# A change to a kernel

A Trainium2 kernel in raw Bass. Each change is traced through the code before it is run; then its result is given, and at the end why.

## The inputs

From the reference program:

~~~python
D_MODEL = 1024
BATCH = 1
SEQ = 1024
DEPTH = 1
DEC_BATCH = 8
DEC_SEQ = 4
PAST_LEN = 8192
PAGE_SIZE = 128
D_CONV = D_MODEL // 2
D_POOL = D_MODEL - D_CONV
D_MIX = D_CONV + D_POOL
CONV_WIDTH = 31
CONV_CTX = CONV_WIDTH - 1
CONV_HEADS = 8
POOL_WINDOWS = (2, 4, 8, 16)
N_POOL_GROUPS = len(POOL_WINDOWS)
POOL_GROUP = D_POOL // N_POOL_GROUPS
POOL_CTX = max(POOL_WINDOWS) - 1
N_MEM = 256
X_HEADS = 4
X_HEAD_DIM = D_MODEL // X_HEADS
D_FF = 4 * D_MODEL
LN_EPS = 1e-5
DN_ALPHA = (2.0 * DEPTH) ** 0.25
DN_BETA = (8.0 * DEPTH) ** -0.25
kernel_name = "hybrid_conv_pool_xattn_decoder_step"
_drawn_inputs = setup_inputs
def setup_inputs(seed: int = 0) -> dict:
    key = jax.random.key(seed)
    ks = iter(jax.random.split(key, 40))
    nrm = lambda shape, scale: jax.random.normal(next(ks), shape, jnp.float32) * scale
    d_in = 2 * D_CONV + D_POOL
    return {
        "x_prompt": nrm((BATCH, SEQ, D_MODEL), 1.0),
        "x_sample": nrm((DEC_BATCH, DEC_SEQ, D_MODEL), 1.0),
        "mem_prompt": nrm((BATCH, N_MEM, D_MODEL), 1.0),
        "cache_mem_k": nrm((DEPTH, DEC_BATCH, N_MEM, X_HEADS, X_HEAD_DIM), 1.0),
        "cache_mem_v": nrm((DEPTH, DEC_BATCH, N_MEM, X_HEADS, X_HEAD_DIM), DN_BETA),
        "state_conv": nrm((DEPTH, DEC_BATCH, CONV_CTX, D_CONV), 0.5),
        "state_pool": nrm((DEPTH, DEC_BATCH, POOL_CTX, D_POOL), 1.0),
        "w_in": nrm((DEPTH, D_MODEL, d_in), D_MODEL ** -0.5),
        "b_in": nrm((DEPTH, d_in), 0.02),
        "conv_w": nrm((DEPTH, CONV_WIDTH, D_CONV), CONV_WIDTH ** -0.5),
        "conv_b": nrm((DEPTH, D_CONV), 0.02),
        "gn_g": 1.0 + nrm((DEPTH, D_CONV), 0.02),
        "gn_b": nrm((DEPTH, D_CONV), 0.02),
        "pool_w": nrm((DEPTH, N_POOL_GROUPS, POOL_GROUP, POOL_GROUP), POOL_GROUP ** -0.5),
        "pool_scale": 1.0 + nrm((DEPTH, D_POOL), 0.1),
        "w_out": nrm((DEPTH, D_MIX, D_MODEL), D_MIX ** -0.5 * DN_BETA),
        "ln1_g": 1.0 + nrm((DEPTH, D_MODEL), 0.02),
        "ln1_b": nrm((DEPTH, D_MODEL), 0.02),
        "xq_w": nrm((DEPTH, D_MODEL, D_MODEL), D_MODEL ** -0.5),
        "xk_w": nrm((DEPTH, D_MODEL, D_MODEL), D_MODEL ** -0.5),
        "xv_w": nrm((DEPTH, D_MODEL, D_MODEL), D_MODEL ** -0.5 * DN_BETA),
        "xo_w": nrm((DEPTH, D_MODEL, D_MODEL), D_MODEL ** -0.5 * DN_BETA),
        "ln2_g": 1.0 + nrm((DEPTH, D_MODEL), 0.02),
        "ln2_b": nrm((DEPTH, D_MODEL), 0.02),
        "w1": nrm((DEPTH, D_MODEL, D_FF), D_MODEL ** -0.5),
        "b1": nrm((DEPTH, D_FF), 0.02),
        "w2": nrm((DEPTH, D_FF, D_MODEL), D_FF ** -0.5 * DN_BETA),
        "b2": nrm((DEPTH, D_MODEL), 0.02),
        "ln3_g": 1.0 + nrm((DEPTH, D_MODEL), 0.02),
        "ln3_b": nrm((DEPTH, D_MODEL), 0.02),
    }
def setup_inputs(seed=0):
    import zlib
    import numpy as np
    out = dict(_drawn_inputs(seed))
    spreads = {}
    factors = {'b_in': 2.689,
     'conv_b': 6.293,
     'gn_g': 21.4,
     'gn_b': 22.128,
     'ln1_g': 2.729,
     'ln1_b': 2.741,
     'ln2_g': 2.706,
     'ln2_b': 2.747,
     'b1': 4.62,
     'b2': 18.826,
     'ln3_g': 7.581,
     'ln3_b': 8.015,
     'pool_scale': 3.84}
    for name, (base, spread) in spreads.items():
        noise = np.random.default_rng([zlib.crc32(name.encode()), seed]).standard_normal(out[name].shape)
        drawn = base * np.exp(spread * noise) if base else spread * noise
        out[name] = __import__('jax').numpy.asarray(drawn.astype(out[name].dtype))
    for name, factor in factors.items():
        out[name] = (out[name] * factor).astype(out[name].dtype)
    return out
~~~

## The kernel

This version passes the check below. Parts that the changes do not touch are left out, as marked.

~~~python
from contextlib import ExitStack
import concourse.bass as bass
from concourse import mybir
P = 128
D = 1024
NB = D // P
TP = 1024
SB, ST = 8, 4
TS = SB * ST
T = TP + TS
D_CONV = 512
CB = D_CONV // P
PB = 4
# ... lines 14 to 16 left out
PCTX = 15
NMEM = 256
HEADS = 4
FF = 4096
FFG = 4
GB = FF // P // FFG
ALPHA = 2.0 ** 0.25
SCALE = 256.0 ** -0.5
EPS = 1e-5
CHUNKS = ((0, 384), (384, 768), (768, 1056))
TILES = tuple(128 * t for t in range(8)) + (T - P,)
NT = len(TILES)
SLAB = NB * P
EXT = TP + CTX
DEXT = ST + CTX
PEXT = TP + PCTX
DPEXT = ST + PCTX
BLK = 2 * T
S_K, S_A, S_P0, S_V, S_P2, S_E1, S_E2, S_XQ, S_XO, S_FF = 0, 8, 16, 18, 26, 28, 32, 36, 44, 52
NSLAB = S_FF + FFG * 2 * GB
# ... lines 37 to 46 left out
SIX = {b: 1 for b in range(6)}
LN_MEAN = {6: 2, 7: 1}
def times(n, banks):
    return {b: n * k for b, k in banks.items()}
LINEAR = (times(4, SIX), (2, 5))
ONE_BANK = ({0: 4, 3: 4}, (0, 3))
ONE_PAIR = (SIX, (2, 5))
# ... lines 54 to 66 stand in the diff
    FREED[_name], FILLED[_name] = dict(_n), dict(_f)
    for _b, _k in _uses.items():
        _n[_b] += _k
        _f[_b] += 0 if _b in _silent else _k
def decoder_step(nc, xT, memT, slabs, pool_w, params, consts, conv_state, pool_state, dec_kv,
# ... lines 72 to 78 left out
    O_XH = BASE
    O_XL = O_XH + NB * T * 4
    O_Q = O_XL + NB * T * 4
    O_W = O_Q + NB * BLK * 4
# ... lines 83 to 86 left out
    O_SMALL = O_CON + NCONST * 4
    def at(name, shape, dt, offset):
        return nc.alloc_sbuf_tensor_at(name, shape, dt, offset=offset)
    xh = at("x_high", [P, NB, T], f32r, O_XH)
    xl = at("x_low", [P, NB, T], f32r, O_XL)
    xf = at("x_full", [P, NB, T], f32, O_XL)
# ... lines 93 to 97 left out
    wh = at("w_high", [P, 2, SLAB], f32r, O_W + 2 * SLAB * 4)
    wl = at("w_low", [P, 2, SLAB], f32r, O_W + 4 * SLAB * 4)
# ... lines 100 to 102 left out
    vh = at("v_high", [P, 2, D], f32r, O_KV + 16384)
    vl = at("v_low", [P, 2, D], f32r, O_KV + 24576)
    vf = at("v_full", [P, 2, D], f32, O_KV + 24576)
    s = at("scratch", [P, 4, T], f32, O_S)
    prob = at("prob", [P, 2, HEADS * NMEM], f32, O_S)
    pth = at("prob_t_high", [P, 2, 4, 2 * P], f32r, O_S + 8192)
    ptl = at("prob_t_low", [P, 2, 4, 2 * P], f32r, O_XH)
    qz = at("dec_q", [P, NB, SB, HEADS * ST], f32, O_XH + 2 * T * 4)
    dkv = at("dec_kv", [P, RING, D], f32, O_XH + 3 * T * 4)
    dprob = at("dec_prob", [HEADS * ST, SB, NMEM], f32, O_S)
# ... lines 113 to 119 stand in the diff
    par = at("params", [P, NPAR], f32, O_PAR)
    con = at("consts", [P, NCONST], f32, O_CON)
    small = at("small", [P, 80], f32, O_SMALL)
    ones = at("ones", [P, 1], f32, O_SMALL + 320)
    poolw = qf[:, CB - 1, BLK - PB * P:BLK]
    inv128, inv64, ident = con[:, 0:P], con[:, P:2 * P], con[:, 2 * P:3 * P]
    def col(name, i=0, n=1):
        c = COLS[name] + i
        return par[:, c:c + n] if isinstance(c, int) else par[:, bass.ds(c, n)]
    ps = [ctx.enter_context(nc.psum_tensor(f"bank{b}", [P, 512], f32)) for b in range(8)]
    sems = {}
    def sem(name):
        if name not in sems:
            sems[name] = ctx.enter_context(nc.semaphore(name))
        return sems[name]
    full = [sem(f"bank_full{b}") for b in range(8)]
    free = [sem(f"bank_free{b}") for b in range(8)]
    split_done, used = sem("split_done"), sem("slab_used")
    class Own:
        def __init__(self, eng, name):
            self.eng, self.sem, self.n = eng, sem(name), 0
        def done(self, ins):
            ins.then_inc(self.sem, 1)
            self.n += 1
            return self.n
        def wait(self, n=None):
            self.eng.wait_ge(self.sem, self.n if n is None else n)
        def link(self, ins):
            self.done(ins)
            self.wait()
# ... lines 150 to 155 left out
    def over_blocks(ap, n=NB):
        return ap.unsqueeze(1).broadcast_to([P, n, ap.shape[-1]])
    def slab_arrived(eng, stage, n, p, c, i, last=2):
        b = 3 * p + c
        if c == last:
            eng.wait_ge(used, n + 1)
        else:
            eng.wait_ge(full[b], FILLED[stage][b] + i + 1)
        return b
# ... lines 165 to 167 left out
    def _(sp):
        def load(n, p):
            sp.dma_start(raw[:, p, :], slabs[bass.ds(n, 1)].rearrange("a p n -> p (a n)")).then_inc(sem(f"raw_in{p}"), 16)
        load(0, 0)
        load(1, 1)
        with sp.Fori(1, (S_XO + 4) // 2) as i:
            for p in range(2):
                sp.wait_ge(split_done, 2 * i + p - 1)
                load(2 * i + p, p)
        sp.wait_ge(sem("x_restored"), 2 * NB)
        for n in range(4 * SB):
            if n >= RING:
                sp.wait_ge(sem("dec_used"), n - RING + 1)
            sp.dma_start(dkv[:, n % RING, :], dec_kv[n]).then_inc(sem(f"dec_in{n % RING}"), 16)
        with sp.Fori((S_XO + 4) // 2, NSLAB // 2) as i:
            for p in range(2):
# ... lines 184 to 190 stand in the diff
        sp.wait_ge(sem("v_out"), 16)
        sp.wait_ge(sem("conv_out"), 32 * CB)
        for g in range(PB):
            sp.wait_ge(sem(f"pool_out{g}"), 32)
    @block.gpsimd
    def _(pool):
        high_done = sem("high_done")
        one = ones[:].broadcast_to([P, SLAB])
        pool.memset(ones[:], 1.0).then_inc(sem("one_set"), 1)
        pool.wait_ge(sem("one_set"), 1)
        def split(n, p, turn):
            pool.wait_ge(sem(f"raw_in{p}"), 16 * (turn + 1))
            if not (isinstance(n, int) and n < 2):
                pool.wait_ge(used, n - 1)
                pool.sem_inc(sem("slot_turned"), 1)
            pool.tensor_tensor(wh[:, p, :], raw[:, p, :], one, ALU.mult).then_inc(high_done, 1)
            pool.wait_ge(high_done, n + 1)
            pool.tensor_tensor(wl[:, p, :], raw[:, p, :], wh[:, p, :].bitcast(f32), ALU.subtract).then_inc(split_done, 1)
        def splits(lo, hi):
            with pool.Fori(lo // 2, hi // 2) as i:
                for p in range(2):
                    split(2 * i + p, p, i)
# ... lines 213 to 218 left out
        pool.memset(qf[:, CB:CB + 2, 0:PCTX], 0.0).then_inc(sem("pad_done"), 1)
        splits(2, 10)
        for i in range(CB):
            split(10 + 2 * i, 0, 5 + i)
            for b in range(6):
                pool.wait_ge(free[b], FREED["A"][b] + i + 1)
            pool.tensor_tensor(qf[:, i, CTX:EXT], s[:, 3, 0:TP], s[:, 2, 0:TP], ALU.mult).then_inc(sem("u_done"), 1)
            pool.tensor_tensor(conv_dec(i)[:, :, CTX:DEXT], by_request(s[:, 3, TP:T]), by_request(s[:, 2, TP:T]),
                               ALU.mult).then_inc(sem("u_done"), 1)
            split(11 + 2 * i, 1, 5 + i)
        splits(18, 28)
        pool.memset(qf[:, CB + 2:CB + 4, 0:PCTX], 0.0).then_inc(sem("pad_done"), 1)
        pool.wait_ge(used, S_E1)
        restore(0)
        restore(1)
        split(28, 0, 14)
# ... lines 235 to 241 stand in the diff
        pool.wait_ge(sem("x_restored"), NB + 3)
        pool.memset(qz[:], 0.0).then_inc(sem("dec_q_zero"), 1)
        pool.wait_ge(sem("dec_q_zero"), 1)
        pool.wait_ge(sem("q_low"), 24)
        for h in range(HEADS):
# ... lines 247 to 253 stand in the diff
            if not (isinstance(n, int) and n == 0):
                pe.wait_ge(free[b], n)
        def product(out, w_high, w_low, x_high, x_low, first, last):
# ... lines 257 to 274 stand in the diff
            return q[:, k, 0, a:z], q[:, k, 1, a:z]
        def mem_parts(k, a, z):
            return mem[:, 0, k, a:z], mem[:, 1, k, a:z]
        def pairs(stage, n0, lo, hi, parts, chunks=CHUNKS, ready=None):
            with pe.Fori(lo, hi) as i:
                for p in range(2):
                    slab(stage, n0 + 2 * i + p, p, i, parts, chunks, ready)
        def first_pair(stage, n0, parts, chunks=CHUNKS, ready=None):
            for p in range(2):
                slab(stage, n0 + p, p, 0, parts, chunks, ready if p == 0 else None)
# ... lines 285 to 294 left out
        with pe.Fori(0, 4) as i:
            for p in range(2):
                pe.wait_ge(split_done, S_V + 2 * i + p + 1)
                for mt in range(2):
# ... lines 299 to 302 left out
                    for k in range(4):
                        w = slice(k * 256, (k + 1) * 256)
                        last = product(ps[b][:, 0:256], mem[:, 0, 4 * p + k, m], mem[:, 1, 4 * p + k, m],
                                       wh[:, p, w], wl[:, p, w], p == 0 and k == 0, p == 1 and k == 3)
                    if mt == 1:
                        last.then_inc(used, 1)
                    elif p == 1:
                        last.then_inc(full[b], 1)
        first_pair("P2", S_P2, x_parts)
        pe.wait_ge(sem("pool_w_in"), 16)
        for g in range(PB):
            pe.wait_ge(sem("delta_done"), 2 * (g + 1))
            for c, (a, z) in enumerate(CHUNKS):
                b = 3 * (g % 2) + c
                take(b, FREED["PM"][b] + g // 2)
                w = poolw[:, g * P:(g + 1) * P]
                zp = min(z, TP)
                last = pe.matmul(ps[b][:, 0:zp - a], w, qf[:, CB + g, PCTX + a:PCTX + zp], start=True, stop=True)
# ... lines 321 to 341 stand in the diff
                o = TILES[t] - CHUNKS[c][0]
                last = pe.transpose(ps[bank][:, o:o + P], tiles[:, t, :], ident)
            last.then_inc(full[bank], 1)
        for i in range(CB):
            pe.wait_ge(sem("conv_kept"), i + 1)
            for c, (a, z) in enumerate(CHUNKS):
                b = 3 * (i % 2) + c
                take(b, FREED["GM"][b] + i // 2)
                pe.matmul(ps[b][:, 0:z - a], inv64, qf[:, i, a:z], start=True, stop=True).then_inc(full[b], 1)
        take(6, FREED["GS"][6])
        for i in range(CB):
            pe.wait_ge(sem("gn_sq"), i + 1)
            for t, t0 in enumerate(TILES):
                o = (i * NT + t) * 2
                last = pe.matmul(ps[6][:, o:o + 2], qf[:, i, T + t0:T + t0 + P], col("half", 0, 2), start=True, stop=True)
        last.then_inc(full[6], 1)
        for i in range(CB):
# ... lines 359 to 392 stand in the diff
                b = 2 * (t % 2) + h // 2
                if h % 2 == 0:
                    take(b, FREED["ATT"][b] + t // 2)
                o = (h % 2) * NMEM
                for k in range(2):
                    f = 2 * h + k
                    tok = slice(t * P, (t + 1) * P)
                    last = product(ps[b][:, o:o + NMEM], q[:, f, 0, tok], q[:, f, 1, tok], kh[:, f, :], kl[:, f, :],
                                   k == 0, k == 1)
                if h % 2 == 1:
                    last.then_inc(full[b], 1)
        def prob_transposes(i, hh):
            for t in range(2):
# ... lines 406 to 408 left out
                for j in range(4):
                    m = (4 * hh + j) * P
                    last = pe.transpose(ps[b][:, j * P:(j + 1) * P], prob[:, t, m:m + P], ident)
                last.then_inc(full[b], 1)
        def values(i, hh):
            pe.wait_ge(sem("prob_t_low"), 2 * (2 * i + hh) + 2)
            for f in range(4):
# ... lines 416 to 418 left out
                for mt in range(2):
                    w = slice((4 * hh + f) * P, (4 * hh + f + 1) * P)
                    j = 2 * (f // 2) + mt
                    last = product(ps[b][:, (f % 2) * 2 * P:(f % 2 + 1) * 2 * P], vh[:, mt, w], vl[:, mt, w],
# ... lines 423 to 438 left out
        ROWS = HEADS * ST
# ... lines 440 to 442 left out
        def dec_scores(n):
            b = n % 4
            take(b, FREED["DEC"][b] + n // 4)
            for k in range(2):
                keys = dec_chunk(2 * n + k)
                for f in range(4):
                    last = pe.matmul(ps[b][0:ROWS, 0:NMEM], qz[:, 4 * k + f, n, :], keys[:, f * NMEM:(f + 1) * NMEM],
                                     start=(k == 0 and f == 0), stop=(k == 1 and f == 3))
                last.then_inc(sem("dec_used"), 1)
        def dec_transposes(n):
# ... lines 453 to 455 left out
            for mt in range(2):
                last = pe.transpose(ps[b][:, mt * ROWS:(mt + 1) * ROWS], dprob[:, n, mt * P:(mt + 1) * P],
                                    ident[0:ROWS, 0:ROWS])
            last.then_inc(sem("dec_pt_full"), 1)
        def dec_values(n):
# ... lines 461 to 464 left out
            for mt in range(2):
                vals = dec_chunk(2 * SB + 2 * n + mt)
                for j in range(2):
                    last = pe.matmul(ps[b + j][0:ROWS, :], dpt[:, n, mt, :], vals[:, j * 512:(j + 1) * 512],
                                     start=(mt == 0), stop=(mt == 1))
                last.then_inc(sem("dec_used"), 1)
        def dec_pick(n):
            pe.wait_ge(sem("dec_o"), 2 * (n + 1))
            for f in range(NB):
                h = f // 2
                last = pe.matmul(ps[2][:, f * TS + n * ST:f * TS + (n + 1) * ST], dout[:, n % 2, f * P:(f + 1) * P],
                                 ident[0:ROWS, h * ST:(h + 1) * ST], start=True, stop=True)
            last.then_inc(sem("dec_picked"), 1)
# ... lines 478 to 485 left out
        take(2, FREED["DEC"][2] + 2)
        for n in range(1, SB):
            dec_values(n)
            dec_pick(n - 1)
# ... lines 490 to 502 stand in the diff
                    pe.wait_ge(sem("hidden_low"), 24 * g + 21)
# ... lines 504 to 514 stand in the diff
        def load(out, in_, name):
            act.dma_start(out, in_).then_inc(sem(name), 16)
        load(memf[:, 1], memT, "mem_in")
        load(par[:], params, "const_in")
        load(con[:], consts, "const_in")
        for b in range(NB):
            load(xf[:, b, :], xT[:, b, :], f"x_in{b}")
        for i in range(CB):
# ... lines 523 to 527 left out
        act.copy(mem[:, 0], memf[:, 1]).then_inc(sem("mem_high"), 1)
# ... lines 529 to 533 left out
            act.copy(xh[:, j, :], xf[:, j, :]).then_inc(sem("x_high"), 1)
# ... lines 535 to 555 left out
        def pool_inputs(stage, n0, g0):
            for p in range(2):
                g = g0 + p
                for c, (a, z) in enumerate(CHUNKS):
                    b = slab_arrived(act, stage, n0 + p, p, c, 0)
                    zp = min(z, TP)
                    ins = act.activation(qf[:, CB + g, PCTX + a:PCTX + zp], ps[b][:, 0:zp - a], ACT.Identity,
                                         bias=col("b_in", 2 * CB + g))
                    if z > TP:
                        own.done(ins)
                        ins = act.activation(pool_dec(g)[:, :, PCTX:DPEXT], by_request(ps[b][:, zp - a:z - a]),
# ... lines 567 to 608 left out
            act.wait_ge(sem("gn_d"), 3 * (i + 1))
# ... lines 610 to 613 left out
        for i in range(CB):
            if i == 3:
                act.wait_ge(full[2], FILLED["GT"][2] + 1)
            src = small[:, 18 * i:18 * (i + 1)].rearrange("p (t g) -> p t g", g=2)
            for g in range(2):
                ins = act.copy(spread[:, i % 3, :, 64 * g:64 * (g + 1)],
# ... lines 620 to 622 left out
                else:
                    own.wait()
                    ins.then_inc(sem("gn_spread_half"), 1)
                    act.wait_ge(sem("gn_spread_half"), i + 1)
                    act.sem_inc(sem("gn_spread"), 1)
        for i in range(CB):
            act.wait_ge(sem("gn_n"), 3 * (i + 1))
            act.activation(qf[:, i, T:2 * T], qf[:, i, 0:T], ACT.Silu, scale=col("gn_g", i), bias=col("gn_b", i))\
                .then_inc(sem("gn_out"), 1)
            act.wait_ge(sem("gn_out"), i + 1)
            act.copy(q[:, i, 0, :], qf[:, i, T:2 * T]).then_inc(sem("mix_high"), 1)
        def ln(n, scr):
            for c, (a, z) in enumerate(CHUNKS):
# ... lines 636 to 658 stand in the diff
                    b = slab_arrived(act, "XQ", S_XQ + 2 * i + p, p, c, i)
                    act.copy(q[:, bass.ds(2 * i + p, 1), 0, a:z], ps[b][:, 0:z - a].unsqueeze(1)).then_inc(sem("q_high"), 1)
        def prob_exp(t):
            act.wait_ge(sem("neg_max"), t + 1)
            for h in range(HEADS):
                b = 2 * (t % 2) + h // 2
                if t >= 2 and h == 0:
                    f = 4 + t % 2
                    act.wait_ge(full[f], FILLED["ATT"][f] + 2 * (t // 2))
                ins = act.activation(prob[:, t % 2, h * NMEM:(h + 1) * NMEM], ps[b][:, (h % 2) * NMEM:(h % 2 + 1) * NMEM],
                                     ACT.Exp, bias=small[:, 8 * (t % 2) + h:8 * (t % 2) + h + 1], scale=SCALE,
                                     accum_out=small[:, 16 + 8 * (t % 2) + h:16 + 8 * (t % 2) + h + 1])
                ins.then_inc(sem("exp_done"), 1)
                if h % 2:
                    act.wait_ge(sem("exp_done"), 4 * t + h + 1)
                    act.sem_inc(free[b], 1)
# ... lines 675 to 706 left out
        def dec_out(n):
# ... lines 708 to 711 left out
            for j in range(2):
                act.copy(dout[:, n % 2, j * 512:(j + 1) * 512], ps[b + j][0:R, :]).then_inc(sem("dec_o"), 1)
            act.wait_ge(sem("dec_o"), 2 * (n + 1))
            for j in range(2):
                act.sem_inc(free[b + j], 1)
        for n in range(SB):
            act.wait_ge(sem("dec_max"), n + 1)
            act.activation(dprob[:, n, :], ps[n % 4][0:R, 0:NMEM], ACT.Exp, bias=small[0:R, 48 + n:49 + n], scale=SCALE,
                           accum_out=small[0:R, 56 + n:57 + n]).then_inc(free[n % 4], 1)
# ... lines 721 to 723 left out
        dec_out(0)
        dec_prob_t(SB - 1)
        for n in range(1, SB):
            dec_out(n)
# ... lines 728 to 734 stand in the diff
                for p in range(2):
                    j = 2 * i + p
                    for c, (a, z) in enumerate(CHUNKS):
                        done = 24 * g + 3 * j + c
                        b = slab_arrived(act, stage, n0 + j, p, c, i)
                        if done >= 6:
                            act.wait_ge(sem("square"), done - 5)
                        act.activation(relu[:, p, a:z], ps[b][:, 0:z - a], ACT.Relu, bias=col("b1", GB * g + j))\
                            .then_inc(free[b], 1)
                        act.wait_ge(sem("square"), done + 1)
                        act.copy(q[:, j, 0, a:z], qf[:, j, T + a:T + z]).then_inc(sem("hidden_high"), 1)
        ln(3, s3)
    @block.vector
    def _(dve):
        own = Own(dve, "dve_own")
        stt, tt, ts = dve.scalar_tensor_tensor, dve.tensor_tensor, dve.tensor_scalar
# ... lines 751 to 753 left out
            dve.wait_ge(sem("x_high"), j + 1)
# ... lines 755 to 779 left out
        def window(g):
# ... lines 781 to 783 left out
            src, sdec = qf[:, CB + g, 0:PEXT], pool_dec(g)
# ... lines 785 to 823 left out
                .then_inc(sem("mix_low"), 1)
        e1 = Own(dve, "e1_sum")
        for j in range(NB):
# ... lines 827 to 829 left out
            m, turn = j % 2, j // 2
# ... lines 831 to 837 left out
        for i in range(CB):
# ... lines 839 to 842 left out
            for c in range(3):
                b = 3 * (i % 2) + c
                dve.wait_ge(free[b], FREED["GM"][b] + i // 2 + 1)
                dve.sem_inc(sem("gn_d"), 1)
        dve.wait_ge(free[6], FREED["GS"][6] + 1)
        dve.reciprocal(small[:, 0:72], small[:, 0:72]).then_inc(sem("gn_rstd"), 1)
        for i in range(CB):
            for c, (a, z) in enumerate(CHUNKS):
                b = 3 * (i % 2) + c
                dve.wait_ge(full[b], FILLED["GT"][b] + i // 2 + 1)
                tt(qf[:, i, a:z], qf[:, i, a:z], ps[b][:, 0:z - a], ALU.mult).then_inc(free[b], 1)
            for c in range(3):
                b = 3 * (i % 2) + c
                dve.wait_ge(free[b], FREED["GT"][b] + i // 2 + 1)
                dve.sem_inc(sem("gn_n"), 1)
        for i in range(CB):
# ... lines 859 to 923 stand in the diff
                    b = 3 * p + c
                    dve.wait_ge(sem("q_high"), 6 * i + 3 * p + c + 1)
                    f = bass.ds(2 * i + p, 1)
                    tt(q[:, f, 1, a:z], ps[b][:, 0:z - a].unsqueeze(1), q[:, f, 0, a:z].bitcast(f32), ALU.subtract)\
                        .then_inc(free[b], 1)
        for b in range(6):
            dve.wait_ge(free[b], FREED["XQ"][b] + 4)
        dve.sem_inc(sem("q_low"), 24)
        def neg_max(t, bank0, heads):
# ... lines 933 to 936 left out
            own.wait()
            ts(small[:, o:o + heads], small[:, o:o + heads], -SCALE, None, ALU.mult).then_inc(sem("neg_max"), 1)
# ... lines 939 to 990 left out
        def dec_max(n):
# ... lines 992 to 994 left out
            ts(c, c, -SCALE, None, ALU.mult).then_inc(sem("dec_max"), 1)
        def dec_norm(n):
            b = n % 4
            dve.wait_ge(free[b], FREED["DEC"][b] + n // 4 + 1)
            own.link(dve.reciprocal(small[0:R, 64 + n:65 + n], small[0:R, 56 + n:57 + n]))
            ts(dprob[:, n, :], dprob[:, n, :], small[0:R, 64 + n:65 + n], None, ALU.mult).then_inc(sem("dec_prob"), 1)
# ... lines 1001 to 1003 left out
                dec_norm(n - 1)
        dec_norm(SB - 1)
        dve.wait_ge(sem("o_high"), 17)
        tt(q[:, :, 1, TP:T], ps[2][:, 0:NMEM].rearrange("p (f n) -> p f n", n=TS), q[:, :, 0, TP:T].bitcast(f32),
# ... lines 1008 to 1032 stand in the diff
                p = j % 2
                for c, (a, z) in enumerate(CHUNKS):
                    done = 24 * g + 3 * j + c
                    dve.wait_ge(free[3 * p + c], FREED[f"W1{g}"][3 * p + c] + j // 2 + 1)
                    full_part = qf[:, j, T + a:T + z]
                    tt(full_part, relu[:, p, a:z], relu[:, p, a:z], ALU.mult).then_inc(sem("square"), 1)
                    dve.wait_ge(sem("hidden_high"), done + 1)
                    tt(q[:, j, 1, a:z], full_part, q[:, j, 0, a:z].bitcast(f32), ALU.subtract).then_inc(sem("hidden_low"), 1)
                if g == 0:
                    own.link(ts(acc[:, j, :], xh[:, j, :].bitcast(f32), ALPHA, col("b2", j), ALU.mult, ALU.add))
                    own.link(stt(acc[:, j, :], xl[:, j, :].bitcast(f32), ALPHA, acc[:, j, :], ALU.mult, ALU.add))
            if g < FFG - 1:
                for j in range(NB):
                    p, i = j % 2, j // 2
                    for c, (a, z) in enumerate(CHUNKS):
                        b = slab_arrived(dve, f"W2{g}", n0 + GB + j, p, c, i)
                        tt(acc[:, j, a:z], acc[:, j, a:z], ps[b][:, 0:z - a], ALU.add).then_inc(free[b], 1)
# ... lines 1050 to 1057 stand in the diff
           ln1_g, ln1_b, xq_w, xk_w, xv_w, xo_w, ln2_g, ln2_b, w1, b1, w2, b2, ln3_g, ln3_b):
    import numpy as np
    import concourse.bacc as bacc
    from concourse import mybir as mb
    from concourse.bass_utils import run_bass_kernel_spmd as run
# ... lines 1063 to 1120 left out
~~~

## The check

Each version is built for the chip and then run in the instruction-level simulator with its race detector on. The run must end, and the outputs must be finite and agree with the reference within bounds. A version can fail by a data race, a semaphore race, a deadlock, NaN or inf, wrong values, a read of memory that it has not written, or a refusal by the build. The simulator fills memory that was never written with NaN and refuses most reads of bytes that still belong to an earlier tile.

## Change 1, to the kernel above

~~~diff
--- before.py
+++ after.py
@@ -54,13 +54,13 @@
 HALVES = (times(4, SIX), (5,))
 STAGES = [("K", *ONE_BANK), ("A", *LINEAR), ("P0", *ONE_PAIR), ("V", {0: 4, 3: 4}, (3,)), ("P2", *ONE_PAIR),
           ("PM", times(2, SIX), ()), ("E1", *HALVES), ("GM", times(2, SIX), ()), ("GS", {6: 1}, ()),
-          ("GT", times(2, SIX), ()), ("E2", *HALVES), ("C1", LN_MEAN, ()), ("S1", {6: 1}, ()), ("T1", SIX, ()),
+          ("GT", times(2, SIX), ()), ("E2", *HALVES), ("C1", LN_MEAN, ()), ("T1", SIX, ()),
           ("XQ", *LINEAR), ("ATT", {0: 4, 1: 4, 2: 4, 3: 4, 4: 8, 5: 8, 6: 8, 7: 8}, ()),
-          ("DEC", {0: 6, 1: 6, 2: 3, 3: 2, 4: 4, 5: 4, 6: 4, 7: 4}, tuple(range(8))), ("XO", *LINEAR), ("C2", LN_MEAN, ()), ("S2", {6: 1}, ()),
+          ("DEC", {0: 6, 1: 6, 2: 3, 3: 2, 4: 4, 5: 4, 6: 4, 7: 4}, tuple(range(8))), ("XO", *LINEAR), ("C2", LN_MEAN, ()),
           ("T2", SIX, ())]
 for _g in range(FFG):
     STAGES += [(f"W1{_g}", *LINEAR), (f"W2{_g}", *LINEAR)]
-STAGES += [("C3", LN_MEAN, ()), ("S3", {6: 1}, ()), ("T3", SIX, ())]
+STAGES += [("C3", LN_MEAN, ()), ("T3", SIX, ())]
 FREED, FILLED = {}, {}
 _n, _f = {b: 0 for b in range(8)}, {b: 0 for b in range(8)}
 for _name, _uses, _silent in STAGES:
@@ -113,7 +113,6 @@
     dpt = at("dec_prob_t", [P, SB, 2, HEADS * ST], f32, O_S + 8192)
     dout = at("dec_out", [HEADS * ST, 2, D], f32, O_XH)
     spread = at("gn_spread", [P, 3, NT, P], f32, O_S)
-    lnspread = at("ln_spread", [P, 2, NT, P], f32, O_Q)
     acc = at("ffn_sum", [P, NB, T], f32, O_KV)
     relu = at("relu", [P, 2, T], f32, O_KV + NB * T * 4)
     s3 = at("ln3_scratch", [P, 4, T], f32, O_XH)
@@ -184,7 +183,7 @@
                 sp.wait_ge(split_done, 2 * i + p - 1)
                 load(2 * i + p, p)
         for c, (a, z) in enumerate(CHUNKS):
-            sp.wait_ge(sem("y_ready"), c + 1)
+            sp.wait_ge(sem("x_norm"), NB * (6 + c + 1))
             sp.dma_start(yT[:, :, a:z], xf[:, :, a:z]).then_inc(sem("y_out"), 16)
         sp.wait_ge(sem("y_out"), 48)
         sp.wait_ge(sem("k_out"), 16)
@@ -235,7 +234,17 @@
         split(29, 1, 14)
         for b in range(2, NB):
             restore(b)
-        splits(30, 46)
+        splits(30, 38)
+        def ln_low(n):
+            for c, (a, z) in enumerate(CHUNKS):
+                for j in range(NB):
+                    pool.wait_ge(sem("x_norm_high"), NB * (3 * (n - 1) + c) + j + 1)
+                    pool.tensor_tensor(xl[:, j, a:z], xf[:, j, a:z], xh[:, j, a:z].bitcast(f32), ALU.subtract)\
+                        .then_inc(sem("x_norm_low"), 1)
+        pool.wait_ge(free[7], FREED["E2"][7])
+        pool.memset(inv64, 1.0 / D).then_inc(sem("inv_d_set"), 1)
+        ln_low(1)
+        splits(38, 46)
         pool.wait_ge(used, S_XQ + 8)
         for b in range(NB):
             restore(b)
@@ -247,7 +256,9 @@
             part = [q[:, 2 * h:2 * h + 2, j, TP:T].bitcast(f32).rearrange("p f (n t) -> p f n t", n=SB) for j in range(2)]
             pool.tensor_tensor(qz[:, 2 * h:2 * h + 2, :, h * ST:(h + 1) * ST], part[0], part[1], ALU.add)\
                 .then_inc(sem("dec_q"), 1)
-        splits(46, NSLAB)
+        splits(46, S_FF + 2)
+        ln_low(2)
+        splits(S_FF + 2, NSLAB)
     @block.tensor
     def _(pe):
         def take(b, n):
@@ -257,18 +268,32 @@
             pe.matmul(out, w_high, x_high, start=first, stop=False)
             pe.matmul(out, w_high, x_low, start=False, stop=False)
             return pe.matmul(out, w_low, x_high, start=False, stop=last)
-        def slab(stage, n, p, i, parts, chunks=CHUNKS, ready=None):
+        def slab_chunk(stage, p, c, i, parts, a, z, ready, signal):
+            b = 3 * p + c
+            take(b, FREED[stage][b] + i)
+            for k in range(NB):
+                if ready:
+                    ready(c, k)
+                w = slice(k * P, (k + 1) * P)
+                high, low = parts(k, a, z)
+                last = product(ps[b][:, 0:z - a], wh[:, p, w], wl[:, p, w], high, low, k == 0, k == NB - 1)
+            last.then_inc(signal, 1)
+        def slab(stage, n, p, i, parts, chunks=CHUNKS, ready=None, after=None):
             pe.wait_ge(split_done, n + 1)
             for c, (a, z) in enumerate(chunks):
-                b = 3 * p + c
-                take(b, FREED[stage][b] + i)
-                for k in range(NB):
-                    if ready:
-                        ready(c, k)
-                    w = slice(k * P, (k + 1) * P)
-                    high, low = parts(k, a, z)
-                    last = product(ps[b][:, 0:z - a], wh[:, p, w], wl[:, p, w], high, low, k == 0, k == NB - 1)
-                last.then_inc(used if c == len(chunks) - 1 else full[b], 1)
+                slab_chunk(stage, p, c, i, parts, a, z, ready, used if c == len(chunks) - 1 else full[3 * p + c])
+                if after:
+                    after(c)
+        def pair_by_chunks(stage, n0, ready):
+            for c, (a, z) in enumerate(CHUNKS):
+                for p in range(2):
+                    if c == 0:
+                        pe.wait_ge(split_done, n0 + p + 1)
+                    slab_chunk(stage, p, c, 0, x_parts, a, z, ready if p == 0 else None, used if c == 2 else full[3 * p + c])
+        def last_pair(stage, n0, parts, n):
+            slab(stage, n0, 0, 3, parts)
+            slab(stage, n0 + 1, 1, 3, parts, after=lambda c: ln_stats(n, c - 1) if c else None)
+            ln_stats(n, 2)
         def x_parts(k, a, z):
             return xh[:, k, a:z], xl[:, k, a:z]
         def q_parts(k, a, z):
@@ -321,21 +346,22 @@
                 if z > TP:
                     last = pe.matmul(ps[b][:, zp - a:z - a], w, pool_dec(g)[:, :, PCTX:DPEXT], start=True, stop=True)
                 last.then_inc(full[b], 1)
-        def half(stage, n0, k0):
-            with pe.Fori(0, 2) as i:
-                for p in range(2):
-                    pe.wait_ge(split_done, n0 + 2 * i + p + 1)
-                    for m in range(2):
-                        for c, (a, z) in enumerate(CHUNKS):
-                            b = 3 * m + c
-                            take(b, FREED[stage][b] + 2 * i + p)
-                            for k in range(4):
-                                w = slice((m * 4 + k) * P, (m * 4 + k + 1) * P)
-                                last = product(ps[b][:, 0:z - a], wh[:, p, w], wl[:, p, w],
-                                               *q_parts(k0 + k, a, z), k == 0, k == 3)
-                            last.then_inc(used if b == 5 else full[b], 1)
+        def half_slab(stage, n, p, turn, k0, after=None):
+            pe.wait_ge(split_done, n + 1)
+            for m in range(2):
+                for c, (a, z) in enumerate(CHUNKS):
+                    b = 3 * m + c
+                    take(b, FREED[stage][b] + turn)
+                    for k in range(4):
+                        w = slice((m * 4 + k) * P, (m * 4 + k + 1) * P)
+                        last = product(ps[b][:, 0:z - a], wh[:, p, w], wl[:, p, w], *q_parts(k0 + k, a, z), k == 0, k == 3)
+                    last.then_inc(used if b == 5 else full[b], 1)
+                    if after and m == 1:
+                        after(c)
         pe.wait_ge(sem("mix_low"), PB)
-        half("E1", S_E1, CB)
+        with pe.Fori(0, 2) as i:
+            for p in range(2):
+                half_slab("E1", S_E1 + 2 * i + p, p, 2 * i + p, CB)
         def spread_back(stage, bank, i, c, tiles):
             take(bank, FREED[stage][bank] + i)
             for t in range(3 * c, min(3 * c + 3, NT)):
@@ -359,34 +385,36 @@
             pe.wait_ge(sem("gn_spread"), i + 1)
             for c in range(3):
                 spread_back("GT", 3 * (i % 2) + c, i // 2, c, spread[:, i % 3])
-        pe.wait_ge(sem("mix_low"), PB + CB)
-        half("E2", S_E2, 0)
-        def ln_first_mean(n, x0):
+        def ln_pivot(n):
+            pe.wait_ge(sem("ln_y"), n)
             for c, (a, z) in enumerate(CHUNKS):
                 b = 6 + c % 2
                 take(b, FREED[f"C{n}"][b] + c // 2)
-                pe.matmul(ps[b][:, 0:z - a], inv128, x0(a, z), start=True, stop=True).then_inc(full[b], 1)
-        def ln_stats(n, sums, squares):
-            pe.wait_ge(sem("ln_sums"), n)
-            take(6, FREED[f"S{n}"][6])
-            for j, src in enumerate((sums, squares)):
-                for t, t0 in enumerate(TILES):
-                    last = pe.matmul(ps[6][:, j * NT + t:j * NT + t + 1], src[:, t0:t0 + P], col("inv_d"),
-                                     start=True, stop=True)
-            last.then_inc(full[6], 1)
-            pe.wait_ge(sem("ln_spread"), 2 * n)
-            for c in range(3):
-                for j in range(2):
-                    spread_back(f"T{n}", 3 * j + c, 0, c, lnspread[:, j])
-        pe.wait_ge(sem("ln_y"), 8)
-        ln_first_mean(1, lambda a, z: xf[:, 0, a:z])
-        ln_stats(1, s[:, 0, :], s[:, 1, :])
+                pe.matmul(ps[b][:, 0:z - a], inv128, xf[:, 0, a:z], start=True, stop=True).then_inc(full[b], 1)
+        def ln_stats(n, c):
+            a, z = CHUNKS[c]
+            src = s3 if n == 3 else s
+            pe.wait_ge(sem("inv_d_set"), 1)
+            pe.wait_ge(sem("ln_d7"), 3 * (n - 1) + c + 1)
+            take(c, FREED[f"T{n}"][c])
+            pe.matmul(ps[c][:, 0:z - a], inv64, src[:, 0, a:z], start=True, stop=False)
+            pe.matmul(ps[c][:, 0:z - a], inv64, xf[:, NB - 1, a:z], start=False, stop=True).then_inc(full[c], 1)
+            pe.wait_ge(sem("ln_sq7"), 3 * (n - 1) + c + 1)
+            take(3 + c, FREED[f"T{n}"][3 + c])
+            pe.matmul(ps[3 + c][:, 0:z - a], inv64, src[:, 1, a:z], start=True, stop=False)
+            pe.matmul(ps[3 + c][:, 0:z - a], inv64, src[:, 3, a:z], start=False, stop=True).then_inc(full[3 + c], 1)
+        pe.wait_ge(sem("mix_low"), PB + CB)
+        half_slab("E2", S_E2, 0, 0, 0)
+        ln_pivot(1)
+        half_slab("E2", S_E2 + 1, 1, 1, 0)
+        half_slab("E2", S_E2 + 2, 0, 2, 0)
+        half_slab("E2", S_E2 + 3, 1, 3, 0, after=lambda c: ln_stats(1, c - 1) if c else None)
+        ln_stats(1, 2)
         def x_normed(n):
             def ready(c, k):
-                if k == 0:
-                    pe.wait_ge(sem("x_norm_low"), 3 * (n - 1) + c + 1)
+                pe.wait_ge(sem("x_norm_low"), NB * (3 * (n - 1) + c) + k + 1)
             return ready
-        first_pair("XQ", S_XQ, x_parts, ready=x_normed(1))
+        pair_by_chunks("XQ", S_XQ, x_normed(1))
         pairs("XQ", S_XQ, 1, 4, x_parts)
         def scores(t):
             for h in range(HEADS):
@@ -490,13 +518,15 @@
         dec_pick(SB - 1)
         pe.wait_ge(sem("o_low"), 2 * 8 + 1)
         first_pair("XO", S_XO, q_parts)
-        pe.wait_ge(sem("ln_y"), 9)
-        ln_first_mean(2, lambda a, z: xf[:, 0, a:z])
-        pairs("XO", S_XO, 1, 4, q_parts)
-        ln_stats(2, s[:, 0, :], s[:, 1, :])
+        ln_pivot(2)
+        pairs("XO", S_XO, 1, 3, q_parts)
+        last_pair("XO", S_XO + 6, q_parts, 2)
         for g in range(FFG):
             n0 = S_FF + g * 2 * GB
-            first_pair(f"W1{g}", n0, x_parts, ready=x_normed(2) if g == 0 else None)
+            if g == 0:
+                pair_by_chunks("W10", n0, x_normed(2))
+            else:
+                first_pair(f"W1{g}", n0, x_parts)
             pairs(f"W1{g}", n0, 1, 4, x_parts)
             def hidden_ready(c, k, g=g):
                 if k == 0:
@@ -504,11 +534,12 @@
                 if k == NB - 1:
                     pe.wait_ge(sem("hidden_low"), 24 * g + 21 + c + 1)
             first_pair(f"W2{g}", n0 + GB, q_parts, ready=hidden_ready)
-            if g == FFG - 1:
-                pe.wait_ge(sem("ln_y"), 10)
-                ln_first_mean(3, lambda a, z: xf[:, 0, a:z])
-            pairs(f"W2{g}", n0 + GB, 1, 4, q_parts)
-        ln_stats(3, s3[:, 0, :], s3[:, 1, :])
+            if g < FFG - 1:
+                pairs(f"W2{g}", n0 + GB, 1, 4, q_parts)
+            else:
+                ln_pivot(3)
+                pairs(f"W2{g}", n0 + GB, 1, 3, q_parts)
+                last_pair(f"W2{g}", n0 + GB + 6, q_parts, 3)
     @block.scalar
     def _(act):
         own = Own(act, "act_own")
@@ -636,23 +667,47 @@
                 b = 6 + c % 2
                 act.wait_ge(full[b], FILLED[f"C{n}"][b] + c // 2 + 1)
                 act.copy(scr[:, 2, a:z], ps[b][:, 0:z - a]).then_inc(free[b], 1)
-            for j in range(NB):
-                act.wait_ge(sem("ln_d"), NB * (n - 1) + j + 1)
+            for j in range(NB - 1):
+                act.wait_ge(sem("ln_d"), (NB - 1) * (n - 1) + j + 1)
                 if j:
-                    act.wait_ge(sem("ln_sq_used"), NB * (n - 1) + j)
+                    act.wait_ge(sem("ln_sq_used"), (NB - 1) * (n - 1) + j)
                 act.activation(scr[:, 3, :], xf[:, j, :], ACT.Square).then_inc(sem("ln_sq"), 1)
-            act.wait_ge(sem("ln_var"), n)
-            act.activation(small[:, 0:NT], small[:, 32:32 + NT], ACT.Sqrt, bias=col("eps")).then_inc(sem("ln_std"), 1)
-            act.wait_ge(sem("ln_e"), n)
-            for j in range(2):
-                act.copy(lnspread[:, j], small[:, 16 * j + 48:16 * j + 48 + NT].unsqueeze(2).broadcast_to([P, NT, P]))\
-                    .then_inc(sem("ln_spread"), 1)
-        def x_high(n):
-            for c, (a, z) in enumerate(CHUNKS):
-                act.wait_ge(sem("x_norm"), NB * (3 * (n - 1) + c + 1))
-                act.copy(xh[:, :, a:z], xf[:, :, a:z]).then_inc(sem("x_norm_high"), 1)
+            act.wait_ge(sem("ln_sq_used"), (NB - 1) * n)
+            def square(c):
+                a, z = CHUNKS[c]
+                act.wait_ge(sem("ln_d7"), 3 * (n - 1) + c + 1)
+                act.activation(scr[:, 3, a:z], xf[:, NB - 1, a:z], ACT.Square).then_inc(sem("ln_sq7"), 1)
+            def mean_square(c):
+                a, z = CHUNKS[c]
+                act.wait_ge(full[c], FILLED[f"T{n}"][c] + 1)
+                act.activation(scr[:, 0, a:z], ps[c][:, 0:z - a], ACT.Square).then_inc(sem("ln_mean_sq"), 1)
+            def std(c):
+                a, z = CHUNKS[c]
+                act.wait_ge(sem("ln_var"), 3 * (n - 1) + c + 1)
+                act.activation(scr[:, 2, a:z], scr[:, 2, a:z], ACT.Sqrt, bias=col("eps")).then_inc(sem("ln_std"), 1)
+            def affine(c, half):
+                a, z = CHUNKS[c]
+                act.wait_ge(sem("ln_scaled"), 2 * (3 * (n - 1) + c) + half + 1)
+                for j in range(4 * half, 4 * half + 5):
+                    if j < 4 * half + 4:
+                        act.activation(xf[:, j, a:z], xf[:, j, a:z], ACT.Identity, scale=col(f"ln{n}_g", j),
+                                       bias=col(f"ln{n}_b", j)).then_inc(sem("x_norm"), 1)
+                    if j > 4 * half and n < 3:
+                        act.wait_ge(sem("x_norm"), NB * (3 * (n - 1) + c) + j)
+                        act.copy(xh[:, j - 1, a:z], xf[:, j - 1, a:z]).then_inc(sem("x_norm_high"), 1)
+            square(0)
+            square(1)
+            mean_square(0)
+            std(0)
+            square(2)
+            for c in range(3):
+                if c < 2:
+                    mean_square(c + 1)
+                affine(c, 0)
+                if c < 2:
+                    std(c + 1)
+                affine(c, 1)
         ln(1, s)
-        x_high(1)
         with act.Fori(0, 4) as i:
             for p in range(2):
                 for c, (a, z) in enumerate(CHUNKS):
@@ -728,7 +783,6 @@
         act.wait_ge(sem("dec_picked"), SB)
         act.copy(q[:, :, 0, TP:T], ps[2][:, 0:NMEM].rearrange("p (f n) -> p f n", n=TS)).then_inc(sem("o_high"), 1)
         ln(2, s)
-        x_high(2)
         for g in range(FFG):
             stage, n0 = f"W1{g}", S_FF + g * 2 * GB
             for i in range(GB // 2):
@@ -859,65 +913,96 @@
             dve.wait_ge(sem("mix_high"), PB + i + 1)
             tt(q[:, i, 1, :], qf[:, i, T:2 * T], q[:, i, 0, :].bitcast(f32), ALU.subtract).then_inc(sem("mix_low"), 1)
         def ln_block(n, scr, j):
+            k = (NB - 1) * (n - 1) + j + 1
             if j == 0:
-                for b, k in LN_MEAN.items():
-                    dve.wait_ge(free[b], FREED[f"C{n}"][b] + k)
+                for b, uses in LN_MEAN.items():
+                    dve.wait_ge(free[b], FREED[f"C{n}"][b] + uses)
             tt(xf[:, j, :], xf[:, j, :], scr[:, 2, :], ALU.subtract).then_inc(sem("ln_d"), 1)
-            dve.wait_ge(sem("ln_d"), NB * (n - 1) + j + 1)
+            dve.wait_ge(sem("ln_d"), k)
             if j == 0:
                 own.done(dve.tensor_copy(scr[:, 0, :], xf[:, j, :]))
             else:
                 own.done(tt(scr[:, 0, :], scr[:, 0, :], xf[:, j, :], ALU.add))
-            dve.wait_ge(sem("ln_sq"), NB * (n - 1) + j + 1)
+            dve.wait_ge(sem("ln_sq"), k)
             own.wait()
             if j == 0:
                 ins = dve.tensor_copy(scr[:, 1, :], scr[:, 3, :])
             else:
                 ins = tt(scr[:, 1, :], scr[:, 1, :], scr[:, 3, :], ALU.add)
             ins.then_inc(sem("ln_sq_used"), 1)
-            dve.wait_ge(sem("ln_sq_used"), NB * (n - 1) + j + 1)
-        def ln_finish(n, out=None):
-            dve.sem_inc(sem("ln_sums"), 1)
-            dve.wait_ge(full[6], FILLED[f"S{n}"][6] + 1)
-            mean, var, rstd, shift = (small[:, o:o + NT] for o in (16, 32, 48, 64))
-            own.link(dve.tensor_copy(mean, ps[6][:, 0:NT]))
-            own.link(tt(var, mean, mean, ALU.mult))
-            tt(var, ps[6][:, NT:2 * NT], var, ALU.subtract).then_inc(free[6], 1)
-            dve.wait_ge(free[6], FREED[f"S{n}"][6] + 1)
-            dve.sem_inc(sem("ln_var"), 1)
-            dve.wait_ge(sem("ln_std"), n)
-            own.link(dve.reciprocal(rstd, small[:, 0:NT]))
-            stt(shift, mean, -1.0, rstd, ALU.mult, ALU.mult).then_inc(sem("ln_e"), 1)
-            for c, (a, z) in enumerate(CHUNKS):
-                for j, op in enumerate((ALU.mult, ALU.add)):
-                    b = 3 * j + c
-                    dve.wait_ge(full[b], FILLED[f"T{n}"][b] + 1)
-                    tt(xf[:, :, a:z], xf[:, :, a:z], over_blocks(ps[b][:, 0:z - a]), op).then_inc(free[b], 1)
-                    dve.wait_ge(free[b], FREED[f"T{n}"][b] + 1)
-                for j in range(NB):
-                    ts(xf[:, j, a:z], xf[:, j, a:z], col(f"ln{n}_g", j), col(f"ln{n}_b", j), ALU.mult, ALU.add)\
-                        .then_inc(sem("x_norm"), 1)
-                if out:
-                    dve.wait_ge(sem("x_norm"), NB * (3 * (n - 1) + c + 1))
-                    dve.sem_inc(sem("y_ready"), 1)
-                else:
-                    dve.wait_ge(sem("x_norm_high"), 3 * (n - 1) + c + 1)
-                    tt(xl[:, :, a:z], xf[:, :, a:z], xh[:, :, a:z].bitcast(f32), ALU.subtract).then_inc(sem("x_norm_low"), 1)
-        for j in range(NB):
-            m, turn = j % 2, j // 2
-            for c, (a, z) in enumerate(CHUNKS):
-                b = 3 * m + c
-                if b == 5:
-                    dve.wait_ge(used, S_E2 + turn + 1)
-                else:
-                    dve.wait_ge(full[b], FILLED["E2"][b] + turn + 1)
-                tt(xf[:, j, a:z], xf[:, j, a:z], ps[b][:, 0:z - a], ALU.add).then_inc(free[b], 1)
-            for c in range(3):
-                dve.wait_ge(free[3 * m + c], FREED["E2"][3 * m + c] + turn + 1)
-            dve.sem_inc(sem("ln_y"), 1)
-        for j in range(NB):
-            ln_block(1, s, j)
-        ln_finish(1)
+            dve.wait_ge(sem("ln_sq_used"), k)
+        def ln_last(n, scr, join):
+            i0 = 3 * (n - 1)
+            def pivoted(c):
+                a, z = CHUNKS[c]
+                join(c, a, z)
+                tt(xf[:, NB - 1, a:z], xf[:, NB - 1, a:z], scr[:, 2, a:z], ALU.subtract).then_inc(sem("ln_d7"), 1)
+            def variance(c):
+                a, z = CHUNKS[c]
+                dve.wait_ge(full[3 + c], FILLED[f"T{n}"][3 + c] + 1)
+                dve.wait_ge(sem("ln_mean_sq"), i0 + c + 1)
+                dve.wait_ge(sem("ln_d7"), i0 + c + 1)
+                tt(scr[:, 2, a:z], ps[3 + c][:, 0:z - a], scr[:, 0, a:z], ALU.subtract).then_inc(free[3 + c], 1)
+                dve.wait_ge(free[3 + c], FREED[f"T{n}"][3 + c] + 1)
+                dve.sem_inc(sem("ln_var"), 1)
+            def centre(c):
+                a, z = CHUNKS[c]
+                dve.wait_ge(full[c], FILLED[f"T{n}"][c] + 1)
+                for h in range(2):
+                    x4 = xf[:, 4 * h:4 * h + 4, a:z]
+                    ins = tt(x4, x4, over_blocks(ps[c][:, 0:z - a], 4), ALU.subtract)
+                    if h == 0:
+                        own.done(ins)
+                    else:
+                        ins.then_inc(free[c], 1)
+            def scale(c):
+                a, z = CHUNKS[c]
+                dve.wait_ge(sem("ln_std"), i0 + c + 1)
+                own.link(dve.reciprocal(scr[:, 2, a:z], scr[:, 2, a:z]))
+                dve.wait_ge(free[c], FREED[f"T{n}"][c] + 1)
+                for h in range(2):
+                    x4 = xf[:, 4 * h:4 * h + 4, a:z]
+                    tt(x4, x4, over_blocks(scr[:, 2, a:z], 4), ALU.mult).then_inc(sem("ln_scaled"), 1)
+            pivoted(0)
+            pivoted(1)
+            variance(0)
+            centre(0)
+            pivoted(2)
+            scale(0)
+            for c in range(1, 3):
+                variance(c)
+                centre(c)
+                scale(c)
+        def joins(arrived, freed, n, scr, add):
+            def join(j, c, a, z):
+                b = arrived(j, c)
+                add(j, c, a, z, ps[b][:, 0:z - a]).then_inc(free[b], 1)
+                return b
+            for j in range(NB - 1):
+                for c, (a, z) in enumerate(CHUNKS):
+                    join(j, c, a, z)
+                for c in range(3):
+                    b = 3 * (j % 2) + c
+                    dve.wait_ge(free[b], freed[b] + j // 2 + 1)
+                if j == 0:
+                    dve.sem_inc(sem("ln_y"), 1)
+                if j == 2:
+                    ln_block(n, scr, 0)
+                    ln_block(n, scr, 1)
+                if j >= 2:
+                    ln_block(n, scr, j)
+            def join_last(c, a, z):
+                b = join(NB - 1, c, a, z)
+                dve.wait_ge(free[b], freed[b] + (NB - 1) // 2 + 1)
+            ln_last(n, scr, join_last)
+        def e2_arrived(j, c):
+            b = 3 * (j % 2) + c
+            if b == 5:
+                dve.wait_ge(used, S_E2 + j // 2 + 1)
+            else:
+                dve.wait_ge(full[b], FILLED["E2"][b] + j // 2 + 1)
+            return b
+        joins(e2_arrived, FREED["E2"], 1, s, lambda j, c, a, z, y: tt(xf[:, j, a:z], xf[:, j, a:z], y, ALU.add))
         with dve.Fori(0, 4) as i:
             for p in range(2):
                 for c, (a, z) in enumerate(CHUNKS):
@@ -1008,25 +1093,8 @@
            ALU.subtract).then_inc(free[2], 1)
         dve.wait_ge(free[2], FREED["DEC"][2] + 3)
         dve.sem_inc(sem("o_low"), 1)
-        def joins(stage, n0, j, add):
-            p, i = j % 2, j // 2
-            for c, (a, z) in enumerate(CHUNKS):
-                b = slab_arrived(dve, stage, n0 + j, p, c, i)
-                add(j, c, a, z, ps[b][:, 0:z - a]).then_inc(free[b], 1)
-            for c in range(3):
-                dve.wait_ge(free[3 * p + c], FREED[stage][3 * p + c] + i + 1)
-            if j == 0:
-                dve.sem_inc(sem("ln_y"), 1)
-        def joins_with_norm(stage, n0, n, scr, add):
-            for j in range(NB):
-                joins(stage, n0, j, add)
-                if j == 2:
-                    ln_block(n, scr, 0)
-                    ln_block(n, scr, 1)
-                if j >= 2:
-                    ln_block(n, scr, j)
-        joins_with_norm("XO", S_XO, 2, s, lambda j, c, a, z, y: stt(xf[:, j, a:z], xf[:, j, a:z], ALPHA, y, ALU.mult, ALU.add))
-        ln_finish(2)
+        joins(lambda j, c: slab_arrived(dve, "XO", S_XO + j, j % 2, c, j // 2), FREED["XO"], 2, s,
+              lambda j, c, a, z, y: stt(xf[:, j, a:z], xf[:, j, a:z], ALPHA, y, ALU.mult, ALU.add))
         for g in range(FFG):
             n0 = S_FF + g * 2 * GB
             for j in range(GB):
@@ -1050,8 +1118,8 @@
                 for b in range(6):
                     dve.wait_ge(free[b], FREED[f"W2{g}"][b] + 4)
             else:
-                joins_with_norm(f"W2{g}", n0 + GB, 3, s3, lambda j, c, a, z, y: tt(xf[:, j, a:z], acc[:, j, a:z], y, ALU.add))
-        ln_finish(3, True)
+                joins(lambda j, c: slab_arrived(dve, f"W2{g}", n0 + GB + j, j % 2, c, j // 2), FREED[f"W2{g}"], 3, s3,
+                      lambda j, c, a, z, y: tt(xf[:, j, a:z], acc[:, j, a:z], y, ALU.add))
     ctx.close()
 def kernel(x_prompt, x_sample, mem_prompt, cache_mem_k, cache_mem_v, state_conv, state_pool,
            w_in, b_in, conv_w, conv_b, gn_g, gn_b, pool_w, pool_scale, w_out,
~~~

### Trace

1. The hunks in order.
 - Stage table: S1, S2 and S3 (bank 6) go. C and T stay.
 - `lnspread` goes.
 - sync: the output wait moves from `y_ready` to `x_norm`.
 - gpsimd: `splits(30, 46)` is cut at 38. New `ln_low`, a memset of `inv64` with `inv_d_set`, `ln_low(2)` after `splits(46, S_FF + 2)`.
 - tensor: `slab_chunk`, an `after` hook, `pair_by_chunks`, `last_pair`.
 - tensor: `half` becomes `half_slab` with `after`.
 - tensor: `ln_pivot`, and `ln_stats`, the latter on banks 0-5 with `inv64`. The E2 slabs are unrolled, and `x_norm_low` counts per block.
 - tensor: XO, W10 and W23 are rewired.
 - scalar: `ln` with square, mean_square, std and affine. `x_high` goes.
 - vector: `ln_block` covers 7 blocks. New `ln_last` and `joins`, replacing `ln_finish` and `joins_with_norm`.

2. Stage counts. Dropping S removes one use of bank 6 per norm. C uses bank 6 twice and bank 7 once, matching `b = 6 + c % 2` over c = 0, 1, 2. T uses banks 0-5 once each: `ln_stats` fills `ps[c]` and `ps[3 + c]`, and `variance` and `centre` free them once each. The counts agree.

3. Output wait. Each norm increments `x_norm` 24 times, 8 per chunk. For n = 3 chunk 0 ends at 48 + 8 = 56, and `NB * (6 + c + 1)` is 56. Chunk 2 gives 72. The ACTIVATEs write `xf[:, j, a:z]` with the increment attached, so the store waits for completed writes.

4. The new constant. `inv64` is `con[:, P:2 * P]`, loaded as a constant and read by the GM matmuls (`pe.matmul(ps[b][:, 0:z - a], inv64, qf[:, i, a:z], ...)`). It is now overwritten with `1.0 / D`. Can the memset land while GM still reads? The printed guard is `pool.wait_ge(free[7], FREED["E2"][7])`. Bank 7 appears in no stage ahead of E2: K and V use 0 and 3, A, P0, P2, PM, E1, GM and GT use 0-5, and GS uses 6. So `FREED["E2"][7]` is 0 and that wait holds at once. The protection must come from the preceding `splits(30, 38)`.

5. Running `splits(30, 38)`: `pool.Fori(15, 19)` with p = 0, 1 gives n = 30, 31, ..., 37. Each split runs `pool.wait_ge(used, n - 1)`:
 - n = 30: used >= 29.
 - n = 34: used >= 33.
 - n = 36: used >= 35.
 - n = 37: used >= 36.
 The memset comes after n = 37 on the Pool queue, so it is issued only once used has reached 36. By the Trainium skill, MATMULs start and complete in program order, and GM precedes E2 on that queue, so GM has ended by then. The overwrite race closes on this line, at the price of tying the memset to used >= 36.

6. What makes used 36? One increment per slab: `slab_arrived` expects `n + 1` after slab n, and `e2_arrived` expects `S_E2 + j // 2 + 1`, 36 for the last. S_E2 is 32, so E2 holds slabs 32-35, and the 36th increment is slab 35's. In `half_slab`: `last.then_inc(used if b == 5 else full[b], 1)`. Bank 5 is m = 1, c = 2, the last product group of the slab.

7. Where does the tensor queue stand before that group? The final E2 call is `half_slab("E2", S_E2 + 3, 1, 3, 0, after=lambda c: ln_stats(1, c - 1) if c else None)`. By hand:
 - m = 0, c = 0, 1, 2: banks 0, 1, 2 filled; no hook.
 - m = 1, c = 0: bank 3 filled; the hook returns None.
 - m = 1, c = 1: bank 4 filled; the hook calls `ln_stats(1, 0)`.
 - m = 1, c = 2: bank 5, increments used to 36. Not yet issued.
 The first wait in `ln_stats(1, 0)` is `pe.wait_ge(sem("inv_d_set"), 1)`. The queue is in order at a semaphore wait, so bank 5's matmuls lie behind it.

8. Who increments `inv_d_set`? Only `pool.memset(inv64, 1.0 / D).then_inc(sem("inv_d_set"), 1)`. It sits behind split(37), which waits for used >= 36. So PE waits for `inv_d_set`, Pool waits for used = 36, and used = 36 is incremented by a matmul behind PE's wait. That is a closed cycle on every schedule.

9. Could the cycle open anywhere? Could used be one higher than counted here? Then split(37) would pass before slab 35 ended, and it would overwrite `wh[:, 1, :]` still being read for bank 5. The slot rule itself (slab 37 reuses slab 35's slot) demands the wait. The V loop increments once per p (`if mt == 1`), and `slab` and `half_slab` once each. The K lines are left out, but `pool.wait_ge(used, S_E1)` and the `n + 1` waits fix the same numbering. Does Fori end at 37 rather than 36? `hi // 2` is 19 and the old call `splits(30, 46)` followed by `splits(46, ...)` needs the exclusive bound, so 37 is included.

10. Without that edge, does the rest of the norm flow? DVE runs pivoted(0), pivoted(1), variance(0), centre(0), then pivoted(2). Only pivoted(2) needs used = 36 through `e2_arrived(7, 2)`. ACT runs square(0), square(1), mean_square(0), std(0), square(2). PE's `ln_stats(1, 0)` needs `ln_d7` 1, `ln_sq7` 1 and banks 0 and 3 freed, all available before chunk 2. So no second cycle shows here; the single bad edge is `inv_d_set`.

11. Later norms. `inv_d_set` stays at 1, so `last_pair` for XO and W23 would not meet this edge. `ln_low(2)` follows split(53), needing used >= 52, and XO (44-51) needs nothing from Pool after its own splits. `pair_by_chunks` has slabs 36 and 37 split before `ln_low(1)` and increments used for p = 0 then p = 1 at c = 2, in the order `slab_arrived` expects.

12. Operands. The memset writes SBUF from Pool. `variance` and `centre` take one PSUM input each, as the Trainium skill on PSUM demands of VectorE. `inv64`, `xf` and `s` are fp32 matmul operands on both sides. Nothing here is refused.

13. Weighing. The cycle in steps 5 to 8 is certain and is met at the first norm, before any later value can be compared. No race found ahead of it. The forecast is a hang: PE at `inv_d_set`, Pool at split(37), with the other engines waiting behind them.

Verdict before the run: it deadlocks (chance of passing: 4 in 100).

### Result

The version deadlocked.

~~~text
DeadlockException: Deadlock detected!
simulate(): machine quiescent with 17 timeline(s) still parked — deadlock:
  core 0 I-10210: parked on SemWait { wait: SyncWait { sync_type: semaphore, id: 116, ant_name: Some("split_done"), wait_mode: sem_ge_reg, wait_value: None, wait_reg: Some("SP_tmp_92") }, receive_overhead_ns: 0 }
  core 0 I-2085: parked on SemWait { wait: SyncWait { sync_type: semaphore, id: 141, ant_name: Some("inv_d_set"), wait_mode: sem_ge_imm, wait_value: Some(1), wait_reg: None }, receive_overhead_ns: 12 }
  core 0 I-412: parked on SemWait { wait: SyncWait { sync_type: semaphore, id: 117, ant_name: Some("slab_used"), wait_mode: sem_ge_reg, wait_value: None, wait_reg: Some("Pool_tmp_399") }, receive_overhead_ns: 8 }
  core 0 I-6969: parked on SemWait { wait: SyncWait { sync_type: semaphore, id: 100, ant_name: Some("bank_full0"), wait_mode: sem_ge_imm, wait_value: Some(25), wait_reg: None }, receive_overhead_ns: 8 }
[cut]
~~~

## Trying a fix

Steps 5 to 8 found it. I-2085 is PE at `inv_d_set` >= 1 in `ln_stats(1, 0)`; I-412 is Pool at `slab_used` in split(37), needing 36. `bank_full0` >= 25 is ACT in `mean_square(0)`, waiting behind PE. The memset must follow GM but precede split(37).

~~~diff
--- before.py
+++ after.py
@@ -235,5 +235,8 @@
         for b in range(2, NB):
             restore(b)
-        splits(30, 38)
+        splits(30, 36)
+        pool.wait_ge(used, S_E2 + 1)
+        pool.memset(inv64, 1.0 / D).then_inc(sem("inv_d_set"), 1)
+        splits(36, 38)
         def ln_low(n):
             for c, (a, z) in enumerate(CHUNKS):
@@ -242,6 +245,4 @@
                     pool.tensor_tensor(xl[:, j, a:z], xf[:, j, a:z], xh[:, j, a:z].bitcast(f32), ALU.subtract)\
                         .then_inc(sem("x_norm_low"), 1)
-        pool.wait_ge(free[7], FREED["E2"][7])
-        pool.memset(inv64, 1.0 / D).then_inc(sem("inv_d_set"), 1)
         ln_low(1)
         splits(38, 46)
~~~

Split(35) needs used >= 34, which slabs 32 and 33 supply before PE reaches `inv_d_set` inside slab 35, so the memset runs and the cycle opens. The explicit wait for 33 places the overwrite after every GM read, since the first E2 slab follows GM on PE. No split is lost or repeated. The remaining risk is a fault in the new norm, hidden until now; banks, counts and chunk waits recount cleanly, so a pass is likelier. Chance of passing: 82 in 100.

The patched version passed the check.

The run confirms that the cycle is gone and that the rest of the norms, which the deadlock had hidden, passes the check; the patched version was not run on a chip. The patch cures the fault and keeps the change whole. Its `pool.wait_ge(used, S_E2 + 1)` states the guard but adds no order, because split(35) has already waited for 34. Register values were not printed, so the 36 comes from the code.

## Why change 1 failed

The rule comes from the code: an in-order queue must not wait for an event whose setter needs that queue's own later increment.

In the kernel before the change the same slot waits stood, but `ln_stats` waited for no memset. Its sums used `col("inv_d")`, and `inv64` kept its loaded value. A chip would hang as well.

The trace in hindsight. The forecast was right. Steps 5 to 8 decided it, and they hold. Recounted: Fori(15, 19) ends at 37, bank 7 has no use before E2, `x_norm` reaches 56 and 72, split(53) needs 52. Step 9 leaned on left-out K lines for the numbering of `used`; the parked Pool and PE waits fit that count, though the register value is not printed. The rest of the first norm in step 10 and the later norms in step 11 were not reached in this version; the patched version ran through them and passed. The trace named no second fault.

To carry over. When a new semaphore wait is placed on an in-order queue, follow the semaphore's setter back along its own queue, and check that none of the waits ahead of the setter needs, directly or through another queue, an increment that stands behind the new wait.
